# A change to a kernel

A Trainium2 kernel in raw Bass. Each change is traced through the code before it is run; then its result is given, and at the end why.

## The inputs

From the reference program:

~~~python
D_MODEL = 1024
BATCH = 1
SEQ = 512
DEPTH = 2
GRID_W = 64
CTX_LEN = 256
N_EVEN = (DEPTH + 1) // 2
N_ODD = DEPTH // 2
RNN_WIDTH = D_MODEL // 2
LRU_HEADS = 8
LRU_HEAD_DIM = RNN_WIDTH // LRU_HEADS
LRU_CONV = 4
LRU_C = 8.0
LRU_A_MIN = 0.9
LRU_A_MAX = 0.999
HYENA_WIDTH = D_MODEL // 2
HYENA_ORDER = 2
HYENA_SHORT_CONV = 3
FILTER_EMB = 33
FILTER_HIDDEN = 64
HYENA_DECAY_TARGET = 1e-2
HYENA_FAST_PCT = 0.3
HYENA_SLOW_PCT = 1.5
HYENA_SHIFT = 0.05
IN_WIDTH = 2 * RNN_WIDTH + (HYENA_ORDER + 1) * HYENA_WIDTH
CONF_KERNEL = 31
N_EXPERTS = 16
EC_CAPACITY = 2
EXPERT_FF = 1024
N_MOD = 6
EPS = 1e-6
DEPTH_2 = 1
N_MIXERS = 4
MIX_WIDTH = 256
HEAD_DIM = 64
N_HEADS = 4
NORM_EPS = 1e-6
NEG_INF = -1e30
GDN_CONV = 4
GDN_CHUNK = 64
SG_CHUNK = 128
SG_GROUPS = 4
SG_GROUP_DIM = MIX_WIDTH // SG_GROUPS
RWKV_DECAY_RANK = 64
RWKV_A_RANK = 64
RWKV_GN_EPS = 64e-5
RW_WIDTH = 3 * MIX_WIDTH + RWKV_DECAY_RANK + RWKV_A_RANK
NSA_KV_DIM = HEAD_DIM
NSA_CMP_LEN = 32
NSA_SEL_BLOCK = 64
def setup_inputs(seed=0):
    out = dict(first_inputs(seed))
    for name, value in second_inputs(seed + 1).items():
        if name != "x":
            out[name + "_2"] = value
    return out
def setup_inputs(seed=0):
    import zlib
    import numpy as np
    out = dict(_drawn_inputs(seed))
    spreads = {}
    factors = {'conv_a_b': 2.772,
     'lru_br': 51.932,
     'lru_bi': 27.395,
     'conv_b_b': 6.671,
     'filt_freq': 2.904,
     'cf_b1': 8.0,
     'cf_dw_b': 7.293,
     'cf_ln_b': 8.0,
     'cf_b2': 8.0,
     'sg_ln_gain_2': 4.685,
     'sg_ln_bias_2': 32.819,
     'sg_b_s_2': 3.004,
     'rw_w_up_2': 3.293,
     'rw_a0_2': 5.545,
     'rw_k_k_2': 136.26,
     'rw_k_a_2': 3.283,
     'rw_gn_bias_2': 8.0,
     'nsa_cmp_pos_2': 4.99,
     'gdn_norm_2': 2.736,
     'rw_gn_gain_2': 2.978}
    for name, (base, spread) in spreads.items():
        noise = np.random.default_rng([zlib.crc32(name.encode()), seed]).standard_normal(out[name].shape)
        drawn = base * np.exp(spread * noise) if base else spread * noise
        out[name] = jnp.asarray(drawn.astype(out[name].dtype))
    for name, factor in factors.items():
        out[name] = (out[name] * factor).astype(out[name].dtype)
    return out
~~~

## The kernel

This version passes the check below. Parts that the changes do not touch are left out, as marked.

~~~python
import itertools
import math
import numpy as np
import concourse.bass as bass
from concourse import mybir
F32 = mybir.dt.float32
ALU = mybir.AluOpType
ACT = mybir.ActivationFunctionType
AXX = mybir.AxisListType.X
P = 128
T = 512
D = 1024
KD = D // P
NT = T // P
TC = 256
NE = 16
NPAIR = NE // 2
# ... lines 18 to 25 left out
EPS = 1e-6
# ... lines 27 to 44 left out
       ("rw_k_k_2", 2), ("rw_k_a_2", 2), ("rw_r_k_2", 2), ("rw_gn_gain_2", 2), ("rw_gn_bias_2", 2),
       ("final_gain_2", 8), ("c", 8), ("c_ctx", 8),
       ("gdn_norm_2", 1), ("filt_b1", 1), ("filt_b2", 1), ("filt_freq0", 1), ("filt_freq1", 1),
       ("gdn_a_log_2", 1), ("gdn_dt_bias_2", 1)]
VOFF, _n = {}, 0
for _name, _w in VEC:
# ... lines 51 to 60 stand in the diff
    _n += _w
NCONST = _n
NFIRST = COFF["blk1"]
def shape_constants():
    c = np.zeros((P, NCONST), np.float32)
    p = np.arange(P)[:, None]
# ... lines 67 to 69 left out
    put("ident", np.eye(P))
    put("ones", np.ones((P, P)))
    put("blk1", (p // 64 == np.arange(P)[None, :] // 64) * 1.0)
    put("i64", (p % 64 == t64) * 1.0)
    put("strict", (p % 64 < t64) * 1.0)
    put("incl", (p % 64 <= t64) * 1.0)
# ... lines 76 to 97 left out
    put("tril", (p <= np.arange(P)[None, :]) * 1.0)
    put("sign", (-1.0) ** np.arange(P)[None, :])
    put("signs", (-1.0) ** p)
    put("strip", (p == 32 * np.arange(4)[None, :]) * 1.0)
    put("strip16", (p == 32 * np.arange(4)[None, :] + 16) * 1.0)
    put("eps16", np.where(p % 32 < 16, EPS, EPS * EPS))
# ... lines 104 to 135 left out
class Kernel:
    def __init__(self, nc, a, known):
# ... lines 138 to 141 left out
        self.C = sb("consts", [P, NCONST])
        self.X = sb("residual", [P, KD, T])
        self.H = sb("normed", [P, KD, T])
        self.R = sb("rms", [P, T])
        self.SQ = sb("squares", [P, 2, T])
# ... lines 147 to 151 left out
        self.RS = [self.R, self.SQ[:, 0, :]]
# ... lines 153 to 156 left out
        self.bank = [nc.alloc_psum_tensor(f"bank{i}", [P, 512], F32) for i in range(8)]
# ... lines 158 to 163 left out
    def up(self, sem, name=None, step=1):
        s = self.sem(sem)
        self.count[sem] += step
        if name is not None:
            assert name not in self.counted, name
            self.counted[name] = (sem, self.count[sem])
        return s, step
    def at(self, name):
        sem, value = self.known[name] if self.known else ("vector", 1)
        return self.sem(sem), value
    def vec(self, ins, name=None):
        ins.then_inc(*self.up("vector", name))
        self.nc.vector.wait_ge(self.sems["vector"], self.count["vector"])
    def act(self, ins, name=None):
        ins.then_inc(*self.up("scalar", name))
        self.nc.scalar.wait_ge(self.sems["scalar"], self.count["scalar"])
    def mm(self, out, lhsT, rhs, start=True, stop=True):
        return self.nc.tensor.matmul(out, lhsT, rhs, start=start, stop=stop, skip_group_check=True)
    def turn(self, out, in_, n=P):
        return self.nc.tensor.transpose(out, in_, self.con("ident", 0, n, 0, n))
# ... lines 184 to 188 left out
    def vector_of(self, name, i=0, n=1, parts=P):
        o = VOFF[name] + i
        return self.V[0:parts, o:o + n]
    def con(self, name, i=0, n=None, p0=0, p1=P):
        o = COFF[name] + i
        return self.C[p0:p1, o:o + (n if n is not None else dict(CONST)[name] - i)]
# ... lines 195 to 206 left out
def fm3(ap, n):
    return ap.rearrange("p (n t) -> p n t", n=n)
# ... lines 209 to 229 left out
def strips_tensor(k, name, c, kd, src, b):
    t = k.nc.tensor
    t.wait_ge(*k.at(f"{name}.sq{c}"))
    for g in range(4):
        ins = k.mm(k.bank[b][32 * g:32 * g + 32, 0:P], k.con("ones", 0, 32), src[:, g * P:(g + 1) * P], c == 0, c == kd - 1)
    ins.then_inc(*k.up("tensor", f"{name}.sum{c}"))
def square_scalar(k, name, c, dst, src, ready, scale=1.0):
    k.nc.scalar.wait_ge(*k.at(ready))
    k.act(k.nc.scalar.activation(dst, src, ACT.Square, scale=scale), f"{name}.sq{c}")
def root_table_scalar(k):
    k.act(k.nc.scalar.activation(k.SM[:, 63:64], k.con("ones", 0, 1), ACT.Sqrt))
def strips_vector(k, name, kd, b, i=0, eps=EPS):
    v, r = k.nc.vector, k.RT[:, i, :]
    v.wait_ge(*k.at(f"{name}.sum{kd - 1}"))
    k.vec(v.tensor_scalar(r, k.bank[b][:, 0:P], 1.0 / D, eps, ALU.mult, ALU.add), f"{name}.mean")
    v.wait_ge(*k.at(f"{name}.root"))
    k.vec(v.reciprocal(r, r))
    apart_vector(k, name, i)
def apart_vector(k, name, i=0, rows=None, strip="strip"):
    rows = k.RT[:, i, :] if rows is None else rows
    k.vec(k.nc.vector.tensor_tensor(fm3(k.RS[i][:, :], 4), rows.unsqueeze(1).broadcast_to([P, 4, P]),
                                    k.con(strip).unsqueeze(2).broadcast_to([P, 4, P]), ALU.mult), f"{name}.strips")
def strips_scalar(k, name, i=0):
    r = k.RT[:, i, :]
    k.nc.scalar.wait_ge(*k.at(f"{name}.mean"))
    k.act(k.nc.scalar.activation(r, r, ACT.Sqrt), f"{name}.root")
def spread_tensor(k, name, b, i=0):
    t = k.nc.tensor
    t.wait_ge(*k.at(f"{name}.strips"))
    k.mm(k.bank[b][:, :], k.con("ones"), k.RS[i][:, :]).then_inc(*k.up("tensor", f"{name}.spread"))
def modulated_vector(k, name, norm, b, src, slot, dst):
    v = k.nc.vector
    v.wait_ge(*k.at(f"{norm}.spread"))
# ... lines 263 to 274 stand in the diff
def modulate_scalar(k, name, shift, dst):
    for c in range(KD):
        k.nc.scalar.wait_ge(*k.at(f"{name}.scaled{c}"))
        k.act(k.nc.scalar.activation(dst(c), dst(c), ACT.Identity, bias=shift(c)), f"{name}.shifted{c}")
def gain_vector(k, slot, norm, off, layer, scale_chunk, r=0):
    v = k.nc.vector
    k.vec(v.tensor_scalar(k.GA[:, slot, :], k.MOD[:, layer, scale_chunk:scale_chunk + 8, r], 1.0, None, ALU.add))
    k.vec(v.tensor_tensor(k.GA[:, slot, :], k.GA[:, slot, :], k.vector_of(norm, off, 8), ALU.mult))
def project_sync(k, name, sources, free=(None, None)):
    all_steps(project_steps(k, name, sources, free))
def project_steps(k, name, sources, free=(None, None)):
    p = k.nc.sync
    for i, src in enumerate(sources):
# ... lines 288 to 362 left out
def pair_scalar(k, f, name, i):
    k.nc.scalar.wait_ge(*k.at(f"{name}.a{i}"))
    k.act(k.nc.scalar.copy(f.u[:, 1 + i % 2, :], k.bank[f.banks[i % 2][0]][:, LOW]), f"{name}.p{i}")
# ... lines 366 to 380 left out
def pair_vector(k, f, name, i, gate, last, between=None):
    v = k.nc.vector
    a, b = (k.bank[n] for n in f.banks[i % 2])
    x0, x1, u = k.X[:, 2 * i, :], k.X[:, 2 * i + 1, :], f.u[:, 0, :]
    def add(x, y, e, done=None):
# ... lines 386 to 413 left out
def dwconv_vector(k, dst, src, n, wname, w0, stride, ntap, lead, bname=None, b0=0, name=None):
# ... lines 415 to 429 left out
def softplus_ratio_vector(k, name, tmp, tmp2, tmp3):
# ... lines 431 to 433 left out
    k.vec(v.reciprocal(tmp2, tmp2))
# ... lines 435 to 440 left out
        k.vec(v.scalar_tensor_tensor(out=tmp3, in0=tmp3, scalar=1.0 / d, in1=tmp2, op0=ALU.add, op1=ALU.mult))
    k.vec(v.scalar_tensor_tensor(out=tmp, in0=tmp3, scalar=1.0, in1=tmp, op0=ALU.add, op1=ALU.mult))
    k.vec(v.tensor_scalar(x, x, 0.0, None, ALU.max))
    k.vec(v.scalar_tensor_tensor(out=x, in0=tmp, scalar=2.0, in1=x, op0=ALU.mult, op1=ALU.add), f"{name}.softplus")
# ... lines 445 to 451 left out
def adaln_sync(k, wm, lo, hi, free=()):
    p, slots = k.nc.sync, wm.shape[1]
    for n in range(lo, hi):
# ... lines 455 to 459 left out
        src = k.a["w_mod"][layer].rearrange("(k p) c -> k p c", p=P)[j % KD][:, (j // KD) * 2048:(j // KD + 1) * 2048]
        p.dma_start(wm[:, (n - lo) % slots, :], src).then_inc(*k.up(f"wm{lo}_{(n - lo) % slots}", f"ad.w{n}", 16))
# ... lines 462 to 482 left out
        ins = k.turn(k.bank[4 + g % 2][:, j * P:(j + 1) * P], rows[:, j * P:(j + 1) * P])
# ... lines 484 to 506 left out
def steps_of(n):
    for _ in range(n):
        yield
class Filters:
    def __init__(self, at):
# ... lines 512 to 515 left out
        self.back = at.sb("hidden_back", [P, T // 2])
# ... lines 517 to 520 left out
        self.parts = at.sb("filt_parts", [P, 4, 2, RW])
        self.folded = at.sb("dft_folded", [P, 2, 2 * T])
        self.edge = at.sb("filt_edge", [1, RW])
class Mixer:
    def __init__(self, k):
        at = Place(k.nc, k.base)
# ... lines 527 to 543 left out
        top = Place(k.nc, (k.nc.sbuf_usable_end - 4 * (KD * TC + TC)) // 32 * 32)
        self.xc = top.sb("ctx", [P, KD, TC])
        self.rc = top.sb("ctx_rms", [P, TC])
        self.ra = k.SQ[:, :, :].rearrange("p s (c t) -> p (s c) t", c=2)
        self.wm = k.X[:, :, :].rearrange("p (s c) t -> p s (c t)", s=2)
def filter_loads(k, m):
# ... lines 550 to 556 left out
    s.dma_start(k.C[:, 0:NFIRST], a["consts"][:, 0:NFIRST]).then_inc(*k.up("consts", "consts", 16))
def data_loads(k, m):
# ... lines 559 to 561 left out
    s.dma_start(k.X[:, :, :], a["x_fm"].rearrange("p (k t) -> p k t", k=KD)).then_inc(*k.up("x_in", "x.in", 16))
# ... lines 563 to 572 left out
def zeros_tensor(k, m, count):
    for _ in range(count):
        k.mm(k.bank[7][:, :], m.gw[:, 0, :], m.gw[:, 4:8, :].rearrange("p a b -> p (a b)"))
def opening_tensor(k, m, f, first, second):
# ... lines 577 to 583 left out
    filter_hidden_tensor(k, f, 1)
    next(first)
    zeros_tensor(k, m, 3)
    next(first)
    zeros_tensor(k, m, 1)
    taps = taps_tensor(k, f, 0)
# ... lines 590 to 606 stand in the diff
        next(second)
# ... lines 608 to 620 stand in the diff
            t.wait_ge(*k.at("sp.kept0.8"))
        cols = slice(n * P, (n + 1) * P)
        if n == 0:
            k.mm(bank[6 + o][0:1, :], f.hid[:, 1, 0:1], f.w3[:, 2 * o, :])
        for q, left in enumerate((f.hid[:, 1, cols], f.back[:, cols])):
            k.mm(bank[q][:, :], left, f.both[:, :])
# ... lines 627 to 629 left out
def bins_tensor(k, f, o):
    t, bank = k.nc.tensor, k.bank
    t.wait_ge(*k.at(f"sp.parts{o}.1"))
    for j in range(9):
# ... lines 634 to 636 left out
        if j < 8:
            part = f.parts[:, (0, 1, 2, 3)[j // 2], :, :]
            for n in range(2):
                ins = k.mm(b[:, :], f.folded[:, n, j * P:(j + 1) * P], part[:, n, :], n == 0, n == 1 and j >= 2)
            if j < 2:
                ins = k.mm(b[:, :], k.con("sign", 0, P, 0, 1), f.edge[:, :], False, True)
        else:
            for n in range(2):
                k.mm(b[0:1, :], k.con("signs"), f.parts[:, 0, n, :], n == 0, False)
            ins = k.mm(b[0:1, :], k.con("ones", 0, 1, 0, 1), f.edge[:, :], False, True)
        ins.then_inc(*k.up("tensor", f"sp.bins{o}.{j}"))
        yield
def sine_vector(k, ps, layer, dst, name):
    v, f = k.nc.vector, k.vector_of(f"filt_freq{layer}", parts=FHID)
    k.vec(v.tensor_scalar(dst, ps, k.vector_of(f"filt_b{layer + 1}", parts=FHID), f, ALU.add, ALU.mult))
    q = k.SQ[0:FHID, 0, :]
# ... lines 653 to 655 left out
    k.vec(v.scalar_tensor_tensor(out=dst, in0=q, scalar=-c1, in1=dst, op0=ALU.mult, op1=ALU.add))
    k.vec(v.scalar_tensor_tensor(out=dst, in0=q, scalar=-(2 * math.pi - c1), in1=dst, op0=ALU.mult, op1=ALU.add))
    k.vec(v.tensor_scalar(dst, dst, 3.1415925, -3.1415925, ALU.min, ALU.max), name)
def opening_vector(k, m, f):
    v, bank, SPL = k.nc.vector, k.bank, k.SPL
# ... lines 661 to 664 left out
    k.vec(v.memset(f.hid[FHID:FHID + 1, 1, :], 1.0), "sp.ones")
# ... lines 666 to 674 left out
    v.wait_ge(*k.at("sp.sin1"))
    k.vec(v.tensor_copy(f.back[:, 0:1], f.hid[:, 1, T // 2:T // 2 + 1]))
    k.vec(v.tensor_copy(f.back[:, 1:T // 2], f.hid[:, 1, T - 1:T // 2:-1]), "sp.back")
    softplus_vector(k, "rate", SPL[:, 0, :], SPL[:, 1, :], SPL[:, 2, :], k.SM[:, 0:8])
    k.vec(v.tensor_scalar(SPL[:, 1, :], SPL[:, 0, :], -0.5 * LRU_C, None, ALU.mult))
    k.vec(v.tensor_scalar(SPL[:, 2, :], SPL[:, 0, :], -LRU_C, None, ALU.mult), "rate")
# ... lines 681 to 707 stand in the diff
    k.vec(v.tensor_tensor(f.w3[:, 2 * o + 1, :], f.w3[:, 2 * o, :], f.w3[:, 2 * o + 1, :], ALU.subtract), f"sp.both{o}")
def taps_vector(k, f, o):
    v, bank, q, parts = k.nc.vector, k.bank, f.q, f.parts
    for n in range(2):
        v.wait_ge(*k.at(f"sp.taps{o}.{n}"))
        for i in range(4):
# ... lines 714 to 717 left out
        k.vec(v.tensor_tensor(parts[:, 0, n, :], q[:, 0, :], q[:, 1, :], ALU.add))
        k.vec(v.tensor_tensor(parts[:, 1, n, :], q[:, 0, :], q[:, 1, :], ALU.subtract))
        k.vec(v.tensor_tensor(parts[:, 2, n, :], q[:, 2, :], q[:, 3, :], ALU.subtract))
        k.vec(v.tensor_tensor(parts[:, 3, n, :], q[:, 2, :], q[:, 3, :], ALU.add), f"sp.parts{o}.{n}" if n else None)
        if n == 0:
            k.vec(v.tensor_tensor(parts[0:1, 0, 0, :], bank[6 + o][0:1, :], f.win[0:1, 0, :], ALU.mult), f"sp.row{o}")
            k.vec(v.tensor_copy(parts[0:1, 1, 0, :], parts[0:1, 0, 0, :]))
            k.vec(v.tensor_copy(parts[0:1, 3, 0, :], q[0:1, 3, :]))
            k.vec(v.tensor_copy(f.edge[:, :], q[0:1, 1, :]))
        yield
def scaled_vector(k, name, c, src, slot, r, dst):
    k.vec(k.nc.vector.scalar_tensor_tensor(out=dst, in0=src, scalar=k.GA[:, slot, c:c + 1], in1=r, op0=ALU.mult, op1=ALU.mult),
          f"{name}.scaled{c}")
def opening_scalar(k, m, f):
# ... lines 732 to 742 left out
    k.act(s.activation(f.hid[0:FHID, 1, :], f.hid[0:FHID, 1, :], ACT.Sin), "sp.sin1")
    softplus_scalar(k, "rate", k.SPL[:, 0, :], k.SPL[:, 1, :])
    s.wait_ge(*k.at("consts"))
    root_table_scalar(k)
    s.wait_ge(*k.at("ctx.in"))
    squares_scalar(k, "rc", lambda c: m.xc[:, c, :], range(KD), TC)
# ... lines 749 to 757 stand in the diff
        if j >= 4:
            c = j - 4
            s.wait_ge(*k.at(f"mc.scaled{c}"))
            k.act(s.activation(m.xc[:, c, :], m.xc[:, c, :], ACT.Identity, bias=k.MOD[:, 0, c, 1:2]), f"mc.shifted{c}")
            s.wait_ge(*k.at(f"mx.scaled{c}"))
            k.act(s.activation(k.H[:, c, :], k.H[:, c, :], ACT.Identity, bias=k.MOD[:, 0, c, 0:1]), f"mx.shifted{c}")
def squares_scalar(k, name, src, chunks, n):
    s = k.nc.scalar
    for c in chunks:
# ... lines 767 to 775 stand in the diff
    if j == 0:
        k.act(s.copy(m.kf[:, o, 8, :], ps[:, :]))
    parts = P if j < 8 else 1
    k.act(s.copy(m.kf[0:parts, o, j, :], ps[0:parts, :]), f"sp.kept{o}.{j}")
UNIT_AFTER = {4: 3, 5: 4, 6: 5, 8: 6, 10: 7}
BLOCKS = [*range(KR, 2 * KR), *range(2 * KR, 20), *range(KR)]
# ... lines 782 to 791 left out
        ins = k.mm(k.bank[b][:, :], k.W[:, n % 2, c, :], k.H[:, c, :], c == 0, c == KD - 1)
    ins.then_inc(*k.up("tensor", f"in{n}.mm"))
def ctx_block_tensor(k, m, n):
# ... lines 795 to 798 left out
    for c in range(KD):
        ins = k.mm(k.bank[6][:, 0:TC], k.W[:, n % 2, c, :], m.xc[:, c, :], c == 0, c == KD - 1)
    ins.then_inc(*k.up("tensor", f"cc{n}.mm"))
def unit_of(m, u):
    c, ctx = u % KR, u < KR
    n = TC if ctx else T
    x = m.ra[:, c, :] if ctx else m.pr[:, KR + c, :]
    return c, n, x, m.slot[:, u % 2, :, :, 0:n], m.tmp[:, u % 2, :, 0:n]
def unit_tensor(k, m, u):
    t, bank = k.nc.tensor, k.bank
    c, n, x, _, _ = unit_of(m, u)
# ... lines 810 to 815 left out
def unit_scalar(k, m, u):
    s, bank = k.nc.scalar, k.bank
# ... lines 818 to 829 left out
    for d in range(2):
        k.act(s.activation(q[:, d, 2, :], q[:, d, 0, :], ACT.Sqrt, scale=-1.0), f"lu{u}.root{d}")
def unit_vector(k, m, u, d):
# ... lines 833 to 835 left out
    v.wait_ge(*k.at(f"lu{u}.root{d}"))
    k.vec(v.scalar_tensor_tensor(out=s, in0=a, scalar=1.0, in1=s, op0=ALU.add, op1=ALU.mult))
    k.vec(v.scalar_tensor_tensor(out=h, in0=a, scalar=1.0, in1=h, op0=ALU.add, op1=ALU.mult))
# ... lines 839 to 856 left out
    t, bank = k.nc.tensor, k.bank
# ... lines 858 to 868 left out
def hyena_turn_scalar(k, m, o):
    k.nc.scalar.wait_ge(*k.at(f"hy{o}.turned"))
    k.nc.scalar.wait_ge(*k.at("lu7.done"))
    for q in range(4):
        k.act(k.nc.scalar.copy(m.zt[:, q, :], k.bank[q][:, :]), f"hy{o}.time{q}")
def hyena_bins_tensor(k, m, o):
    t, bank = k.nc.tensor, k.bank
# ... lines 876 to 885 left out
def hyena_products_vector(k, m, o):
    v, bank, kf, sd = k.nc.vector, k.bank, m.kf, m.sd
    q0, q1 = k.SQ[:, 0, :], k.SQ[:, 1, :]
# ... lines 889 to 899 left out
def hyena_back_tensor(k, m, o):
    t, bank = k.nc.tensor, k.bank
    t.wait_ge(*k.at("hy.idft"))
    t.wait_ge(*k.at(f"hy{o}.product{NT - 1}"))
    for c in range(KR):
        for q in range(2):
            for j in range(NT):
                ins = k.mm(bank[c][:, q * TC:(q + 1) * TC], m.sd[:, q, j, c * P:(c + 1) * P], m.inv[:, NT * q + j, :],
                           j == 0, j == NT - 1)
        ins.then_inc(*k.up("tensor", f"hy{o}.back{c}"))
def hyena_out_vector(k, m, o, c):
    v, z, b = k.nc.vector, m.pr[:, 8 + c, :], k.bank[c]
    front, back = z[:, 0:T // 2], z[:, T - 1:T // 2 - 1:-1]
    bias = k.vector_of("filt_bias", 4 * o + c)
    v.wait_ge(*k.at(f"hy{o}.back{c}"))
    k.vec(v.scalar_tensor_tensor(out=front, in0=front, scalar=bias, in1=b[:, 0:TC], op0=ALU.mult, op1=ALU.add))
    k.vec(v.scalar_tensor_tensor(out=back, in0=back, scalar=bias, in1=b[:, 0:TC], op0=ALU.mult, op1=ALU.add))
    k.vec(v.tensor_tensor(front, front, b[:, TC:T], ALU.add))
    k.vec(v.tensor_tensor(back, back, b[:, TC:T], ALU.subtract))
# ... lines 919 to 935 left out
        ins = k.mm(k.bank[4 + i % 4][:, :], out_weights(k, m, i % 3)[:, c, :], m.pr[:, 4 + c, :], c == 0, c == KD - 1)
# ... lines 937 to 956 left out
def out_vector(k, m, experts):
# ... lines 958 to 960 left out
    for i in range(KD):
        v.wait_ge(*k.at(f"wo.mm{i}"))
        k.vec(v.scalar_tensor_tensor(out=k.X[:, i, :], in0=k.bank[4 + i % 4][:, :], scalar=k.MOD[:, 0, 16 + i, 0:1],
                                     in1=k.X[:, i, :], op0=ALU.mult, op1=ALU.add), f"wo.out{i}")
ROWS_BEHIND = (5, 7, 9, 11, 13, 14, 15)
ROWS_WITH = {7: 1, 9: 1, 11: 1, 13: 1, 15: 1, 16: 1, 17: 2, 18: 1}
def mixer0_sync(k, m, experts):
    p, a = k.nc.sync, k.a
    all_steps(adaln_sync(k, m.filters.wm, 0, KD))
    rows = adaln_sync(k, m.filters.wm, KD, 2 * KD, [f"ad.row{n}" for n in (6, 7, 5)])
    for _ in range(3):
# ... lines 972 to 977 left out
    all_steps(rows)
# ... lines 979 to 982 left out
    p.wait_ge(*k.at(f"mx.scaled{KD - 1}"))
    next(rows)
    next(rows)
    p.dma_start(k.C[:, NFIRST:], a["consts"][:, NFIRST:]).then_inc(*k.up("consts_more", "consts.more", 16))
    for n in range(2, 20):
        block_sync(k, n)
        for _ in range(ROWS_WITH.get(n, 0)):
            next(rows)
    all_steps(rows)
    p.wait_ge(*k.at(f"ad.row{NEARLY - 1}"))
    p.dma_start(k.X[:, :, :], a["x_fm"].rearrange("p (k t) -> p k t", k=KD)).then_inc(*k.up("x_in", "x.again", 16))
    out_sync(k, m, experts)
def mixer0_tensor(k, m, experts):
# ... lines 996 to 999 left out
    t.wait_ge(*k.at(f"mx.shifted{KD - 1}"))
# ... lines 1001 to 1003 left out
    for n in range(KR):
        ctx_block_tensor(k, m, n)
        block_tensor(k, n, 7, f"cx.conv{n - 1}" if n else "sp.row1")
        if n == 1:
            all_steps(bins_tensor(k, m.filters, 1))
        if n:
            unit_tensor(k, m, n - 1)
        else:
            all_steps(second)
# ... lines 1013 to 1032 left out
def mixer0_vector(k, m, experts):
# ... lines 1034 to 1037 left out
    for n in range(KR):
        v.wait_ge(*k.at(f"cc{n}.mm"))
        dwconv_vector(k, m.ra[:, n, :], k.bank[6][:, 0:TC], TC, "conv_a_w", n, KR, 4, 1, "conv_a_b", n,
# ... lines 1041 to 1068 left out
    all_steps(rows)
# ... lines 1070 to 1079 left out
def mixer0_scalar(k, m):
# ... lines 1081 to 1093 left out
    for c in range(KD):
        square_scalar(k, "e0.n", c, k.H[:, c, :], k.X[:, c, :], f"wo.out{c}")
# ... lines 1096 to 1098 left out
class Experts:
    def __init__(self, k, layer):
        L, at = f"_{layer}", Place(k.nc, k.base)
        self.layer, self.name = layer, f"e{layer}"
        ring = at.sb("experts" + L, [P, NRING - 2, 4, FF])
        self.ht = at.sb("h_tm" + L, [P, NT, D])
# ... lines 1105 to 1108 left out
        self.mx = at.sb("max8" + L, [NE, 8])
        self.pm = at.sb("pick" + L, [P, NT, 2, CAP])
        self.pt, self.tok = k.R, k.mrow
# ... lines 1112 to 1114 left out
        self.yy = at.sb("y" + L, [P, D])
# ... lines 1116 to 1130 left out
        self.hs = k.SQ
        up = [(i, q, e, j) for i in range(NPAIR) for e in range(2) for j in range(2) for q in (1, 3)]
        down = [(i, 2, f, j) for i in range(NPAIR) for f in range(2) for j in range(2)]
        self.order = sorted(up + down, key=lambda x: x[0])
        self.unit = {x: n for n, x in enumerate(self.order)}
# ... lines 1136 to 1146 left out
        src = k.a["exp_w2"][m.layer].rearrange("i f j p (k c) -> i f j p k c", k=4)[i, e, j]
    else:
        src = k.a[f"exp_w{q}"][m.layer].rearrange("e j p (k f) -> e j p k f", k=4)[2 * i + e, j]
# ... lines 1150 to 1176 left out
def router_vector(k, m):
# ... lines 1178 to 1182 left out
    shift = k.MOD[:, m.layer, 24:24 + KD, 0].unsqueeze(2).broadcast_to([P, KD, NE])
    k.vec(v.tensor_tensor(m.rg[:, 0:KD, 0:NE], m.rt[:, :, :], shift, ALU.mult))
    k.vec(v.tensor_reduce(m.sh[:, :], m.rg[:, 0:KD, 0:NE].rearrange("p k e -> p e k"), AXX, ALU.add))
    k.vec(v.tensor_tensor(m.rg[:, 0:KD, 0:NE], m.rt[:, :, :], k.GA[:, 2, :].unsqueeze(2).broadcast_to([P, KD, NE]), ALU.mult),
          f"{m.name}.gains")
def route_sums_tensor(k, m, c, squares):
# ... lines 1189 to 1192 left out
    for left, src in ((m.rg[:, c, :], k.X[:, c, :]), (m.rg[:, KD, :], squares)):
# ... lines 1194 to 1196 left out
    if c == 0:
        ins = k.mm(b[:, P:P + NE], k.con("ones"), m.sh[:, :], False, True)
    ins.then_inc(*k.up("tensor", f"{m.name}.n.sum{c}"))
def route_tensor(k, m):
    t, bank, name = k.nc.tensor, k.bank, m.name
# ... lines 1202 to 1208 left out
        ins = k.turn(bank[2][0:NE, n * P:(n + 1) * P], m.pb[:, n, :])
# ... lines 1210 to 1213 left out
    for q, r in enumerate(("chosen", "ranks")):
# ... lines 1215 to 1220 left out
def tokens_tensor(k, m, n):
    t = k.nc.tensor
    for h in range(2):
        if n >= 2:
            t.wait_ge(*k.at(f"{m.name}.ht{n - 2}.{h}"))
        for c in range(4):
            ins = k.turn(k.bank[4 + (2 * n + h) % 4][:, c * P:(c + 1) * P], k.X[:, 4 * h + c, n * P:(n + 1) * P])
        ins.then_inc(*k.up("tensor", f"{m.name}.h_tm{n}.{h}"))
def route_scalar(k, m):
    s, bank, name = k.nc.scalar, k.bank, m.name
    s.wait_ge(*k.at(f"{name}.mean"))
    k.act(s.activation(m.rs[:, :], m.rs[:, :], ACT.Sqrt), f"{name}.root")
    k.act(s.activation(k.SM[:, 62:63], k.con("ones", 0, 1), ACT.Exp))
# ... lines 1234 to 1241 left out
def route_vector(k, m):
    v, bank, name, SM = k.nc.vector, k.bank, m.name, k.SM
    v.wait_ge(*k.at(f"{name}.n.sum{KD - 1}"))
# ... lines 1245 to 1248 left out
    k.vec(v.tensor_scalar(m.rs[:, :], lg[:, :, NE], 1.0 / D, EPS, ALU.mult, ALU.add), f"{name}.mean")
    v.wait_ge(*k.at(f"{name}.root"))
    k.vec(v.reciprocal(m.rs[:, :], m.rs[:, :]))
    k.vec(v.tensor_tensor(pr, lg[:, :, 0:NE], m.rs[:, :].unsqueeze(2).broadcast_to([P, NT, NE]), ALU.mult))
    k.vec(v.tensor_tensor(pr, pr, m.raw[:, P:P + NE].unsqueeze(1).broadcast_to([P, NT, NE]), ALU.add))
    k.vec(v.tensor_reduce(SM[:, 0:NT], pr, AXX, ALU.max))
    k.vec(v.tensor_tensor(pr, pr, SM[:, 0:NT].unsqueeze(2).broadcast_to([P, NT, NE]), ALU.subtract), f"{name}.centred")
# ... lines 1256 to 1258 left out
    k.vec(v.reciprocal(SM[:, 8:8 + NT], SM[:, 8:8 + NT]))
    k.vec(v.tensor_tensor(pr, pr, SM[:, 8:8 + NT].unsqueeze(2).broadcast_to([P, NT, NE]), ALU.mult), f"{name}.softmax")
    v.wait_ge(*k.at(f"{name}.probs"))
    wk = m.wk
    for r in range(CAP // 8):
        left = wk[:, r % 2, :] if r else bank[2][0:NE, :]
        k.vec(v.max(m.mx[:, :], left))
        k.vec(v.match_replace(wk[:, (r + 1) % 2, :], m.mx[:, :], left, -1.0))
# ... lines 1267 to 1279 left out
def pick_vector(k, m, i):
    iota = k.con("iota", 0, CAP).unsqueeze(1).unsqueeze(1).broadcast_to([P, NT, 2, CAP])
    so = m.sl[:, :, 2 * i:2 * i + 2].unsqueeze(3).broadcast_to([P, NT, 2, CAP])
# ... lines 1283 to 1287 left out
        ins = k.mm(b[:, 0:NE + 1], picked(m, i)[:, n, :, :].rearrange("p e c -> p (e c)"), m.told[:, n, :], n == 0, n == NT - 1)
    ins.then_inc(*k.up("tensor", f"{m.name}.found{i}"))
def places_vector(k, m, i):
# ... lines 1291 to 1295 left out
    for e, r in enumerate(HALVES):
# ... lines 1297 to 1358 left out
    t, bank = k.nc.tensor, k.bank
    t.wait_ge(*k.at(f"{m.name}.hs{i}.{e}"))
    for c in range(4):
        ins = k.turn(bank[2 + e][:, c * P:(c + 1) * P], m.hs[:, e, c * P:(c + 1) * P])
    ins.then_inc(*k.up("tensor", f"{m.name}.hidden{i}.{e}"))
def hidden_scalar(k, m, i, e):
    k.nc.scalar.wait_ge(*k.at(f"{m.name}.hidden{i}.{e}"))
    k.act(k.nc.scalar.copy(m.hst[:, e, :, :], fm3(k.bank[2 + e][:, :], 4)), f"{m.name}.hst{i}.{e}")
def scatter_bank(k, i, c):
    return k.bank[4 + c % (4 if i == NPAIR - 1 else 2)]
def scatter_tensor(k, m, i, chunks=range(KD)):
    t, back = k.nc.tensor, 4 if i == NPAIR - 1 else 2
    t.wait_ge(*k.at(f"{m.name}.pt{i}"))
    for c in chunks:
        t.wait_ge(*k.at(f"{m.name}.yy{i}.{c}"))
        if c >= back:
            t.wait_ge(*k.at(f"{m.name}.add{i}.{c - back}"))
        k.mm(scatter_bank(k, i, c)[:, :], m.yy[:, c * P:(c + 1) * P], m.pt[:, :]).then_inc(
            *k.up("tensor", f"{m.name}.scatter{i}.{c}"))
def scatter_vector(k, m, i, chunks=range(KD)):
    v = k.nc.vector
    for c in chunks:
        v.wait_ge(*k.at(f"{m.name}.scatter{i}.{c}"))
        k.vec(v.scalar_tensor_tensor(out=k.X[:, c, :], in0=scatter_bank(k, i, c)[:, :], scalar=k.MOD[:, m.layer, 40 + c, 0:1],
                                     in1=k.X[:, c, :], op0=ALU.mult, op1=ALU.add), f"{m.name}.add{i}.{c}")
# ... lines 1384 to 1403 left out
def down_scalar(k, m, i, f):
    k.nc.scalar.wait_ge(*k.at(f"{m.name}.down{i}.{f}.1"))
    k.act(k.nc.scalar.copy(m.yy[:, 512 * f:512 * f + 512], k.bank[f][:, :]))
    for c in range(4 * f, 4 * f + 4):
        k.here_as(f"{m.name}.yy{i}.{c}", "scalar")
def down_part_scalar(k, m, i, f, g):
    o = 512 * f + 256 * g
    k.nc.scalar.wait_ge(*k.at(f"{m.name}.down{i}.{f}.1.{g}"))
    k.act(k.nc.scalar.copy(m.yy[:, o:o + 256], k.bank[1 + g][:, 0:256]))
# ... lines 1413 to 1415 left out
    t, bank = k.nc.tensor, k.bank
# ... lines 1417 to 1508 left out
        at = Place(k.nc, k.base)
# ... lines 1510 to 1515 left out
def mixer1_sync(k, m, experts):
    rows, slots = adaln_sync(k, m.wm, NEARLY, len(ROWS)), m.wm.shape[1]
    for i, _ in enumerate(project_steps(k, "c1", [k.blocks("cf_w1", c + KD * q) for c in range(KD) for q in range(2)])):
# ... lines 1519 to 1522 left out
    all_steps(rows)
# ... lines 1524 to 1531 left out
    all_steps(blocks)
def mixer1_tensor(k, m, experts):
    t, bank = k.nc.tensor, k.bank
# ... lines 1535 to 1542 left out
    for _ in range(KD):
# ... lines 1544 to 1561 left out
    pairs_tensor(k, m.fast, "c2", k.H, KD // 2, squares, "cf.ready", lambda: all_steps(rows))
    squares(KD // 2)
    fence(k, "layer1", "tensor")
def mixer1_scalar(k, m):
# ... lines 1566 to 1580 left out
    for c in range(KD):
        k.act(s.activation(k.X[:, c, :], k.X[:, c, :], ACT.Identity, bias=k.SM[:, c:c + 1]), f"cf.raised{c}")
    root_table_scalar(k)
    for i in range(1, KD // 2 + 1):
        if i < KD // 2:
            pair_scalar(k, m.fast, "c2", i)
        for c in (2 * i - 2, 2 * i - 1):
            square_scalar(k, "e1.n", c, m.y[:, c, :], k.X[:, c, :], f"c2.out{c}")
    fence(k, "layer1", "scalar")
def mixer1_vector(k, m, experts):
    v, bank, u, gs = k.nc.vector, k.bank, m.u, m.gs
    gain_vector(k, 0, "norm1_g", 8, 1, 8)
    strips_vector(k, "c0", KD, 3)
    modulated_vector(k, "c0", "c0", 2, lambda c: k.X[:, c, :], 0, lambda c: k.H[:, c, :])
# ... lines 1595 to 1610 left out
    v.wait_ge(*k.at(f"cm.sum{KD - 1}"))
    k.vec(v.tensor_scalar(k.RT[:, 0, :], bank[3][:, 0:P], -1.0 / D, None, ALU.mult))
    apart_vector(k, "cm")
    rows_vector(k, 4, m.rows)
    v.wait_ge(*k.at("cm.spread"))
# ... lines 1616 to 1618 left out
    v.wait_ge(*k.at("cn.spread"))
# ... lines 1620 to 1637 left out
        at = Place(k.nc, k.base)
# ... lines 1639 to 1654 left out
        self.at, self.til, self.qt, self.aq, self.kh = (d.sb("delta_" + n, [P, 4, T]) for n in ("at", "til", "qt", "aq", "kh"))
        self.bv, self.aak, self.ark, self.vv, self.kv = (d.sb("delta_" + n, [P, 2, T]) for n in ("bv", "aak", "ark", "v", "kv"))
        self.lam = d.sb("delta_lam", [P, 4, NCH])
        self.z3, self.up = self.ys[:, 4, :], self.ys[:, 5, 0:256]
# ... lines 1659 to 1689 left out
    t, H = k.nc.tensor, k.H
# ... lines 1691 to 1724 left out
def fast_scalar(k, m):
    s, early = k.nc.scalar, early_scalar(k, m)
    s.wait_ge(*k.at("small.mm"))
    k.act(s.copy(m.sl[:, :], k.bank[6][0:96, :]), "small.raw")
    for i in range(1, NPAIRS):
# ... lines 1730 to 1733 left out
        k.act(s.copy(m.fu[:, 1 + i % 2, :], a[:, LOW]), f"w2.p{i}")
        next(early, None)
        s.wait_ge(*k.at(f"w2.c{i}"))
        k.act(s.copy(m.pj[:, 2 * i, LOW], a[:, LOW]), f"w2.c11.{i}")
# ... lines 1738 to 1746 left out
def fast_vector(k, m):
    v, H, ft, early = k.nc.vector, k.H, m.ft, early_vector(k, m)
# ... lines 1749 to 1759 left out
    for i in range(1, NPAIRS):
# ... lines 1761 to 1772 left out
        k.vec(v.tensor_tensor(rows[:, T // 2:3 * (T // 2)].rearrange("p (q t) -> p q t", q=2),
                              b[:, :].rearrange("p (q t) -> p q t", q=2), u2.unsqueeze(1).broadcast_to([P, 2, T // 2]), ALU.add),
              f"w2.out{i}")
def early_vector(k, m):
    v, PJ, SL, SM = k.nc.vector, m.pj, m.sl, k.SM
    x, t1, t2, t3, lw = SL[0:4, :], m.vv[0:4, 0, :], m.vv[0:4, 1, :], m.kv[0:4, 0, :], m.kv[:, 1, :]
    k.vec(v.tensor_scalar(x, x, k.vector_of("gdn_dt_bias_2", parts=4), None, ALU.add), "gdt.in")
# ... lines 1780 to 1787 left out
    k.vec(v.tensor_tensor_scan(t1, k.con("reset", p1=4), x, 0.0, ALU.mult, ALU.add))
# ... lines 1789 to 1800 left out
        k.vec(v.scalar_tensor_tensor(out=y, in0=lw, scalar=k.vector_of("rw_mu_2", c), in1=y, op0=ALU.mult, op1=ALU.add),
              f"rw.mixed{c}")
        if c % 2 or c == 6:
            yield
def early_scalar(k, m):
# ... lines 1806 to 1809 left out
    k.act(s.activation(SM[0:4, 0:1], k.vector_of("gdn_a_log_2", parts=4), ACT.Exp))
# ... lines 1811 to 1865 left out
        ins = k.mm(b[:, :], w[:, c, :], k.H[:, c, :], c == 0, c == KD - 1)
# ... lines 1867 to 1871 left out
    t, H, a, b = k.nc.tensor, k.H, k.bank[3], k.bank[7]
# ... lines 1873 to 1995 left out
    v, H, t = k.nc.vector, k.H, g.t
# ... lines 1997 to 2018 left out
def head_sums_tensor(k, name, after, src, b):
    k.nc.tensor.wait_ge(*k.at(after))
    k.mm(k.bank[b][:, :], k.con("blk1"), src).then_inc(*k.up("tensor", name))
    yield
def head_strips_tensor(k, m, name, i, after, src, b, last):
# ... lines 2024 to 2026 left out
        ins = k.mm(k.bank[b][32 * g:32 * g + 32, 0:P], m.heads[:, 32 * i:32 * i + 32], src[:, g * P:(g + 1) * P], i == 0, last)
    if last:
        ins.then_inc(*k.up("tensor", f"{name}.strips"))
def head_mean_vector(k, name, b, scale, eps, rt):
    k.nc.vector.wait_ge(*k.at(f"{name}.strips"))
    k.vec(k.nc.vector.tensor_scalar(rt, k.bank[b][:, 0:P], scale, eps, ALU.mult, ALU.add), f"{name}.mean")
def head_root_scalar(k, name, rt):
    k.nc.scalar.wait_ge(*k.at(f"{name}.mean"))
    k.act(k.nc.scalar.activation(rt, rt, ACT.Sqrt), f"{name}.root")
def head_root_vector(k, m, name, rt, rs):
    v = k.nc.vector
    v.wait_ge(*k.at(f"{name}.root"))
# ... lines 2039 to 2041 left out
def head_spread_tensor(k, m, name, i, rs, b):
    k.nc.tensor.wait_ge(*k.at(f"{name}.roots"))
    k.mm(k.bank[b][:, :], m.heads[:, (i + 1) * P:(i + 2) * P], rs).then_inc(*k.up("tensor", f"{name}.spread{i}"))
def head_square_scalar(k, name, after, dst, src, scale=1.0):
    k.nc.scalar.wait_ge(*k.at(after))
    k.act(k.nc.scalar.activation(dst, src, ACT.Square, scale=scale), name)
def head_centre_vector(k, name, i, x, b):
    v = k.nc.vector
    v.wait_ge(*k.at(f"{name}.sum{i}"))
    k.vec(v.scalar_tensor_tensor(out=x, in0=k.bank[b][:, :], scalar=-1.0 / HD, in1=x, op0=ALU.mult, op1=ALU.add),
          f"{name}.centred{i}")
def head_scaled_vector(k, name, i, x, gain, b):
    v = k.nc.vector
    v.wait_ge(*k.at(f"{name}.spread{i}"))
    k.vec(v.scalar_tensor_tensor(out=x, in0=x, scalar=gain, in1=k.bank[b][:, :], op0=ALU.mult, op1=ALU.mult), f"{name}.scaled{i}")
# ... lines 2057 to 2062 left out
def to_rows_tensor(k, name, b, src, dst=HALVES):
# ... lines 2064 to 2074 left out
def gdn_prepare_tensor(k, m, filler):
    t, bank, PJ, SL = k.nc.tensor, k.bank, m.pj, m.sl
# ... lines 2077 to 2090 left out
    for p in range(2):
# ... lines 2092 to 2094 left out
        k.mm(bank[1][:, :], k.con("selb", p * P, P, 32, 36), SL[32:36, :]).then_inc(*k.up("tensor", f"gp{p}.spread"))
        yield
        yield
        for _ in range(5 - 2 * p):
# ... lines 2099 to 2126 left out
        for _ in range(5 - 2 * p):
# ... lines 2128 to 2132 left out
def gdn_prepare_vector(k, m):
    v, bank, PJ, SL, SM = k.nc.vector, k.bank, m.pj, m.sl, k.SM
# ... lines 2135 to 2147 left out
    for p in range(2):
        q, key, val = PJ[:, p, :], PJ[:, 2 + p, :], PJ[:, 4 + p, :]
        yield
        v.wait_ge(*k.at(f"gp{p}.spread"))
        k.vec(v.tensor_copy(B, bank[0][:, :]))
        k.vec(v.tensor_copy(BB, bank[1][:, :]))
        k.vec(v.tensor_tensor(fm3(E, NCH), fm3(B, NCH), k.con("i64").unsqueeze(1).broadcast_to([P, NCH, CH]), ALU.mult))
# ... lines 2155 to 2162 left out
        k.vec(v.scalar_tensor_tensor(out=m.til[:, p, :], in0=key, scalar=-1.0, in1=B, op0=ALU.mult, op1=ALU.mult))
# ... lines 2164 to 2171 left out
        k.vec(v.scalar_tensor_tensor(out=E, in0=E, scalar=-1.0, in1=BB, op0=ALU.mult, op1=ALU.mult))
# ... lines 2173 to 2208 left out
    t, bank, PJ = k.nc.tensor, k.bank, m.pj
# ... lines 2210 to 2243 left out
    s, bank, PJ = k.nc.scalar, k.bank, m.pj
# ... lines 2245 to 2270 left out
def rwkv_prepare_vector(k, m):
    v, bank, PJ = k.nc.vector, k.bank, m.pj
# ... lines 2273 to 2276 left out
    for p in range(2):
# ... lines 2278 to 2284 left out
        v.wait_ge(*k.at(f"rp.spread{p}"))
        k.vec(v.scalar_tensor_tensor(out=kk, in0=key, scalar=k.vector_of("rw_k_k_2", p), in1=bank[6][:, :], op0=ALU.mult, op1=ALU.mult))
        k.vec(v.tensor_scalar(e, aa, 1.0, k.vector_of("rw_k_a_2", p), ALU.subtract, ALU.mult))
        k.vec(v.scalar_tensor_tensor(out=key, in0=e, scalar=1.0, in1=key, op0=ALU.add, op1=ALU.mult))
        k.vec(v.tensor_tensor(aa, aa, kk, ALU.mult))
        k.vec(v.scalar_tensor_tensor(out=e, in0=r, scalar=k.vector_of("rw_r_k_2", p), in1=key, op0=ALU.mult, op1=ALU.mult),
              f"rp{p}.rk")
# ... lines 2292 to 2590 left out
UNITS = [(n // 2, n % 2, 2 * (n % 3)) for n in range(2 * NT)]
# ... lines 2592 to 2675 left out
def scores_tensor(k, m, n):
    t, bank = k.nc.tensor, k.bank
    c, hp, _ = UNITS[n]
    n1, n2, _ = blocks_of(m, c)
# ... lines 2680 to 2687 left out
    for e, r in enumerate(HALVES):
        _, b, o = score_banks(k, n, e)
# ... lines 2690 to 2938 left out
def two_sums_tensor(k, e, c):
# ... lines 2940 to 2943 left out
    ins.then_inc(*k.up("tensor", f"n1.sum{c}"))
def two_norms_vector(k):
    v, bank, r = k.nc.vector, k.bank, k.RT[:, 0, :]
    v.wait_ge(*k.at(f"n1.sum{KD - 1}"))
    k.vec(v.tensor_scalar(r, bank[3][:, 0:P], 1.0 / D, k.con("eps16"), ALU.mult, ALU.add), "n1.mean")
    v.wait_ge(*k.at("n1.root"))
# ... lines 2950 to 2952 left out
    v.wait_ge(*k.at("n2.spread"))
# ... lines 2954 to 2956 left out
def small_vector(k, m):
# ... lines 2958 to 2960 left out
    v.wait_ge(*k.at("n1.spread"))
# ... lines 2962 to 2964 left out
def second_vector(k, m):
# ... lines 2966 to 2991 left out
    v.wait_ge(*k.at("n3.spread"))
# ... lines 2993 to 2995 left out
def build(nc, a, known):
# ... lines 2997 to 3032 left out
    for c in range(KD):
        p.wait_ge(*k.at(f"n3.out{c}"))
        p.dma_start(out[:, c, :], k.X[:, c, :]).then_inc(*k.up("out", f"stored{c}", 16))
# ... lines 3036 to 3114 left out
~~~

## The check

Each version is built for the chip and then run in the instruction-level simulator with its race detector on. The run must end, and the outputs must be finite and agree with the reference within bounds. A version can fail by a data race, a semaphore race, a deadlock, NaN or inf, wrong values, a read of memory that it has not written, or a refusal by the build. The simulator fills memory that was never written with NaN and refuses most reads of bytes that still belong to an earlier tile.

## Change 1, to the kernel above

~~~diff
--- before.py
+++ after.py
@@ -51,10 +51,10 @@
     VOFF[_name] = _n
     _n += _w
 NVEC = _n
-CONST = [("ident", 128), ("ones", 128), ("sign", 128), ("signs", 1), ("blk1", 128), ("i64", 64), ("strict", 64), ("incl", 64),
+CONST = [("ident", 128), ("ones", 128), ("sign", 128), ("signs", 1), ("strip", 4), ("blk1", 128), ("i64", 64), ("strict", 64), ("incl", 64),
          ("level", LEVELS * 64), ("reset", 512), ("sela", 256), ("selb", 256),
          ("iota", 128), ("dist", 512), ("distw", 384), ("cdist", 4 * 32), ("cseen", 4),
-         ("tril", 128), ("strip", 4), ("strip16", 4), ("eps16", 1)]
+         ("tril", 128), ("strip16", 4), ("eps16", 1)]
 COFF, _n = {}, 0
 for _name, _w in CONST:
     COFF[_name] = _n
@@ -263,12 +263,20 @@
     for c in range(KD):
         k.vec(v.scalar_tensor_tensor(out=dst(c), in0=src(c), scalar=k.GA[:, slot, c:c + 1], in1=k.bank[b][:, :],
                                      op0=ALU.mult, op1=ALU.mult), f"{name}.scaled{c}")
-def rms_tensor(k, name, kd, n, b=7):
-    for c in range(kd):
+def rms_tensor(k, name, groups, b):
+    for c in range(KD):
         k.nc.tensor.wait_ge(*k.at(f"{name}.sq{c}"))
-        k.mm(k.bank[b][:, 0:n], k.con("ones"), k.SQ[:, c % 2, 0:n], c == 0, c == kd - 1).then_inc(
-            *k.up("tensor", f"{name}.sum{c}"))
-        yield
+        groups_tensor(k, name, c, groups, k.SQ[:, c % 2, :], b)
+        yield
+def groups_tensor(k, name, c, groups, src, b):
+    for g in range(groups):
+        ins = k.mm(k.bank[b][32 * g:32 * g + 32, 0:P], k.con("ones", 0, 32), src[:, g * P:(g + 1) * P], c == 0, c == KD - 1)
+    ins.then_inc(*k.up("tensor", f"{name}.sum{c}"))
+def groups_spread_tensor(k, name, groups, b):
+    parts = 32 * groups
+    k.nc.tensor.wait_ge(*k.at(f"{name}.strips"))
+    k.mm(k.bank[b][:, 0:groups * P], k.con("ones", p1=parts), k.R[0:parts, 0:groups * P]).then_inc(
+        *k.up("tensor", f"{name}.spread"))
 def all_steps(stream):
     for _ in stream:
         pass
@@ -590,17 +598,19 @@
     next(taps)
     next(first)
     t.wait_ge(*k.at("consts"))
-    all_steps(rms_tensor(k, "rc", KD, TC, 7))
+    all_steps(rms_tensor(k, "rc", 2, 7))
     next(first)
     all_steps(taps)
+    groups_spread_tensor(k, "rc", 2, 7)
     t.wait_ge(*k.at("sp.row0"))
-    for c, _ in enumerate(rms_tensor(k, "rx", KD, T, 6)):
+    for c, _ in enumerate(rms_tensor(k, "rx", 4, 6)):
         if c in (1, 4, 7):
             next(first)
     t.wait_ge(*k.at("sp.folded"))
     for j, _ in enumerate(bins_tensor(k, f, 0)):
         if j == 1:
             all_steps(first)
+            groups_spread_tensor(k, "rx", 4, 6)
         if j in (3, 5, 7, 8):
             next(second)
     for _ in taps_tensor(k, f, 1):
@@ -608,13 +618,13 @@
         next(second)
 def constants_tensor(k, b, count):
     for _ in range(count):
-        k.mm(k.bank[b][:, 0:NFIRST - 1], k.con("ones"), k.C[:, 0:NFIRST - 1])
+        k.mm(k.bank[b][:, 0:384], k.con("ones"), k.C[:, 0:384])
 def taps_tensor(k, f, o):
     t, bank = k.nc.tensor, k.bank
     for n in range(2):
         t.wait_ge(*k.at(f"sp.both{o}"))
-        if n == 0 and o == 0:
-            t.wait_ge(*k.at("sp.back"))
+        if n == 0:
+            t.wait_ge(*k.at("rc.rms" if o else "sp.back"))
         if n:
             t.wait_ge(*k.at(f"sp.windowed{o}.{n - 1}"))
         elif o:
@@ -681,27 +691,33 @@
     v.wait_ge(*k.at("sp.win"))
     taps = taps_vector(k, f, 0)
     next(taps)
-    mean_vector(k, "rc", KD, TC, m.rc, 7)
+    mean_vector(k, "rc", 2, m.rc[0:64, 0:P], 7)
     all_steps(taps)
-    inverse_vector(k, "rc", TC, m.rc)
-    mean_vector(k, "rx", KD, T, k.R, 6)
+    inverse_vector(k, "rc", 2, m.rc[0:64, 0:P])
+    mean_vector(k, "rx", 4, m.rc[:, P:2 * P], 6)
     rows_vector(k, 0, k.mrow)
-    inverse_vector(k, "rx", T, k.R)
+    v.wait_ge(*k.at("rc.spread"))
+    inverse_vector(k, "rx", 4, m.rc[:, P:2 * P])
     mods_vector(k, 0)
     both_vector(k, f, 1)
     gain_vector(k, 0, "norm1_g", 0, 0, 8)
     gain_vector(k, 1, "norm1_g", 0, 0, 8, 1)
+    v.wait_ge(*k.at("rc.rms"))
+    v.wait_ge(*k.at("rx.spread"))
     for c in range(KD):
         scaled_vector(k, "mc", c, m.xc[:, c, :], 1, m.rc[:, :], m.xc[:, c, :])
-        scaled_vector(k, "mx", c, k.X[:, c, :], 0, k.R[:, :], k.H[:, c, :])
+        scaled_vector(k, "mx", c, k.X[:, c, :], 0, bank[6][:, :], k.H[:, c, :])
     all_steps(taps_vector(k, f, 1))
-def mean_vector(k, name, kd, n, r, b):
+def mean_vector(k, name, groups, r, b):
     v = k.nc.vector
-    v.wait_ge(*k.at(f"{name}.sum{kd - 1}"))
-    k.vec(v.tensor_scalar(r[:, 0:n], k.bank[b][:, 0:n], 1.0 / D, EPS, ALU.mult, ALU.add), f"{name}.mean")
-def inverse_vector(k, name, n, r):
-    k.nc.vector.wait_ge(*k.at(f"{name}.root"))
-    k.vec(k.nc.vector.reciprocal(r[:, 0:n], r[:, 0:n]), f"{name}.rms")
+    v.wait_ge(*k.at(f"{name}.sum{KD - 1}"))
+    k.vec(v.tensor_scalar(r, k.bank[b][0:32 * groups, 0:P], 1.0 / D, EPS, ALU.mult, ALU.add), f"{name}.mean")
+def inverse_vector(k, name, groups, r):
+    v, parts = k.nc.vector, 32 * groups
+    v.wait_ge(*k.at(f"{name}.root"))
+    k.vec(v.reciprocal(r, r))
+    k.vec(v.tensor_tensor(fm3(k.R[0:parts, 0:groups * P], groups), r.unsqueeze(1).broadcast_to([parts, groups, P]),
+                          k.con("strip", 0, groups, 0, parts).unsqueeze(2).broadcast_to([parts, groups, P]), ALU.mult), f"{name}.strips")
 def both_vector(k, f, o):
     v = k.nc.vector
     k.vec(v.tensor_tensor(f.both[:, :], f.w3[:, 2 * o, :], f.w3[:, 2 * o + 1, :], ALU.add))
@@ -749,9 +765,12 @@
     s.wait_ge(*k.at("x.in"))
     s.wait_ge(*k.at(f"rc.sum{KD - 1}"))
     squares_scalar(k, "rx", lambda c: k.X[:, c, :], range(3), T)
-    root_scalar(k, "rc", TC, m.rc)
+    root_scalar(k, "rc", m.rc[0:64, 0:P])
     squares_scalar(k, "rx", lambda c: k.X[:, c, :], range(3, KD), T)
-    root_scalar(k, "rx", T, k.R)
+    root_scalar(k, "rx", m.rc[:, P:2 * P])
+    s.wait_ge(*k.at("rc.spread"))
+    s.wait_ge(*k.at("rx.strips"))
+    k.act(s.copy(m.rc[:, :], k.bank[7][:, 0:TC]), "rc.rms")
     for j in range(KD + 4):
         if j < 9:
             kept_scalar(k, m, 0, j)
@@ -767,9 +786,9 @@
         if c >= 2:
             s.wait_ge(*k.at(f"{name}.sum{c - 2}"))
         k.act(s.activation(k.SQ[:, c % 2, 0:n], src(c), ACT.Square), f"{name}.sq{c}")
-def root_scalar(k, name, n, r):
+def root_scalar(k, name, r):
     k.nc.scalar.wait_ge(*k.at(f"{name}.mean"))
-    k.act(k.nc.scalar.activation(r[:, 0:n], r[:, 0:n], ACT.Sqrt), f"{name}.root")
+    k.act(k.nc.scalar.activation(r, r, ACT.Sqrt), f"{name}.root")
 def kept_scalar(k, m, o, j):
     s, ps = k.nc.scalar, k.bank[j % 4]
     s.wait_ge(*k.at(f"sp.bins{o}.{j}"))
~~~

### Trace

1. The hunks in order:
- CONST: `("strip", 4)` moves from the tail to before `blk1`. Touches COFF and NFIRST.
- `rms_tensor`: one full matmul per chunk becomes `groups` matmuls into 32-partition strips, columns 0:128. `groups_spread_tensor` is new; it reads `k.R` and writes `groups*P` columns of a bank.
- `opening_tensor`: rc with 2 groups in bank 7, rx with 4 groups in bank 6. An rc spread stands after `all_steps(taps)`, before the rx sums; an rx spread stands at j == 1 of the bins.
- `constants_tensor`: width fixed at 384. `taps_tensor`: o = 1 waits on `rc.rms`.
- `opening_vector`: means go into `m.rc[0:64, 0:P]` and `m.rc[:, P:2*P]`; strips go into `k.R`; mx now reads bank 6.
- `mean_vector`, `inverse_vector`: new shapes, and a product with `strip`.
- `opening_scalar`: roots on the new slices, plus a copy from bank 7 to `m.rc`, named `rc.rms`.
- `root_scalar`: loses its width argument.

2. Constants. The old order gives ident 0, ones 128, sign 256, signs 384, blk1 385, so NFIRST was 385 and NFIRST-1 = 384. In the new order strip is at 385..388 and blk1 at 389, so NFIRST = 389. The literal 384 equals the old width. Does `strip` arrive before its new early use? `k.C[:, 0:NFIRST]` carries it under `consts`, and `put("strip", ...)` goes by name. The strips on Vector follow `rc.root`. Scalar produces that after `s.wait_ge(*k.at("consts"))`, so the load has landed. Closed.

3. Strip sums. For rc, g = 0, 1 write bank 7 partitions 0..31 and 32..63, columns 0..127, from `SQ[:, c%2, 0:128]` and `[128:256]`; TC = 256 covers these exactly. For rx, g = 0..3 reach 512 columns. `start` is c == 0 for each g. Does the second g's start clear the first's bits? The Trainium skill's PSUM page puts the zero region at bank × written quadrants, so each g clears only its own quadrant. Closed. `ins.then_inc` sits on the last g. The tensor-engine page says matmuls complete in program order, so that increment covers all of the groups.

4. Shapes. `m.rc[0:64, 0:P]` is [64,128], and `bank[7][0:64, 0:P]` matches it. `fm3(k.R[0:64, 0:256], 2)` is [64,2,128]; the row broadcast and the strip broadcast are both [64,2,128]. In rx everything is [128,4,128]. The spread contracts over 64 or 128 partitions: row 32g of strip g is the only nonzero one, so each column block g receives its own row. The two spreads produce 256 and 512 columns, each within one bank. The values would be right.

5. Reuse of `k.R`. rx strips overwrite what the rc spread reads. Vector has `v.wait_ge(*k.at("rc.spread"))` before `inverse_vector(k, "rx", ...)`. Closed. The scalar copy over all of `m.rc` waits on `rc.spread` and `rx.strips`, and both are past the last Vector reads of the row slices. Closed.

6. Does the new rc spread on Tensor wait on something that needs later Tensor work? The new Tensor order is:
 - `all_steps(rms_tensor(k, "rc", 2, 7))`
 - `next(first)`, `all_steps(taps)`
 - `groups_spread_tensor(k, "rc", 2, 7)`, which begins `wait_ge(*k.at(f"{name}.strips"))`
 - wait on `sp.row0`, then `rms_tensor(k, "rx", 4, 6)`, which produces `rx.sum0` .. `rx.sum7`.

 `rc.strips` comes from Vector's `inverse_vector(k, "rc", ...)`, whose first line is `v.wait_ge(*k.at(f"{name}.root"))`, that is `rc.root`.

7. `rc.root` comes from Scalar. The Scalar order is: wait `x.in`, wait `rc.sum7`, `squares_scalar(k, "rx", ..., range(3), T)`, then `root_scalar(k, "rc", m.rc[0:64, 0:P])`. Run by hand:
 - c = 0: no wait, writes `SQ[:, 0]`, `rx.sq0`.
 - c = 1: no wait, writes `SQ[:, 1]`, `rx.sq1`.
 - c = 2: `if c >= 2: s.wait_ge(*k.at(f"{name}.sum{c - 2}"))` waits on `rx.sum0`.

 `rx.sum0` is incremented by `groups_tensor` at c = 0 of the rx sums, which Tensor issues only after the rc spread.

8. Could the shared counter let the wait pass early? `up` numbers each name by the running count on `tensor`. `rx.sum0` therefore has a value above that of `rc.spread`, which is itself not incremented before `rc.strips`. All Tensor increments ahead of the spread sum to less than the awaited value. The count stops there, so the wait at c = 2 cannot be met.

9. The cycle: Tensor at `rc.strips` → Vector at `rc.root` → Scalar at `rx.sum0` → Tensor behind the spread. Each engine takes its stream in order and a wait holds what follows. Before the change nothing between the rc and rx sums waited on the rc inverse: Tensor produced `rx.sum0` after `sp.row0`, and Scalar went on. `sp.row0` comes from Vector's `all_steps(taps)`, ahead of the inverse, so that order was free of the cycle. No omitted line lies between the quoted steps of Scalar or Tensor here.

10. Could Vector reach the inverse wait in the first place? `mean_vector(k, "rc", ...)` needs `rc.sum7`, which is produced. `all_steps(taps)` needs the n = 1 tap matmuls, which stand before the spread on Tensor. So Vector arrives at `rc.root` and stops, on every schedule.

11. The remaining places. `taps_tensor` o = 1 waits on `rc.rms` before it writes bank 7 row 0, which protects the scalar copy's read. The rx spread stands at j == 1 of the bins: `rx.strips` needs `rx.root`, whose squares need rx sums already issued by then. Vector's intervening `rows_vector` takes rows from `first`, and `all_steps(first)` precedes the spread. mx reads bank 6 after waiting on `rx.spread`; o = 0 used bank 6 row 0 only before `sp.row0`. No earlier fault appears here.

12. The strip arithmetic, the shapes and the buffer reuse stand up. The placement of the rc spread ahead of the rx sums closes a three-engine cycle through the third rx square. It does not depend on timing and comes before any output exists. The forecast is a deadlock in the opening.

Verdict before the run: it deadlocks (chance of passing: 3 in 100).

### Result

The version deadlocked.

~~~text
DeadlockException: Deadlock detected!
simulate(): machine quiescent with 12 timeline(s) still parked — deadlock:
  Core 0: ACT waits for PE, PE waits for DVE, DVE waits for ACT.
  Core 0: ACT is stuck at I-4394 (Activation, kernel.py:788): tensor (Sem102) is 17 and must be >= 19. PE I-6618 (Matmult, kernel.py:181) would add 1, but PE is stuck at it; 987 more instructions would add to it.
  Core 0: PE is stuck at I-6618 (Matmult, kernel.py:181): vector (Sem101) is 59 and must be >= 61. DVE I-288 (Reciprocal, kernel.py:718) would add 1, but DVE is stuck at it; 1663 more instructions would add to it.
  Core 0: DVE is stuck at I-288 (Reciprocal, kernel.py:718): scalar (Sem105) is 18 and must be >= 20. ACT I-4394 (Activation, kernel.py:788) would add 1, but ACT is stuck at it; 759 more instructions would add to it.
  Core 0: PL is stuck at I-14747 (EventSemaphore): e0.rows0 (Sem139) is 0 and must be >= 16. ACT I-4777 (DMACopy, kernel.py:1260) would add 16, but comes 247 instructions after I-4394, where ACT is stuck.
  Core 0: SP is stuck at I-14792 (DMACopy, kernel.py:469): tensor (Sem102) is 17 and must be >= 25. PE I-6618 (Matmult, kernel.py:181) would add 1, but PE is stuck at it; 987 more instru
~~~

## Trying a fix

Steps 7 to 9 found it: ACT at I-4394 needs tensor 19 (`rx.sum0`), PE at I-6618, the rc spread, needs vector 61 (`rc.strips`), DVE needs scalar 20 (`rc.root`). The spread must follow `rx.sum0`; after the rx loop, no square waits behind it.

~~~diff
--- before.py
+++ after.py
@@ -602,9 +602,9 @@
     next(first)
     all_steps(taps)
-    groups_spread_tensor(k, "rc", 2, 7)
     t.wait_ge(*k.at("sp.row0"))
     for c, _ in enumerate(rms_tensor(k, "rx", 4, 6)):
         if c in (1, 4, 7):
             next(first)
+    groups_spread_tensor(k, "rc", 2, 7)
     t.wait_ge(*k.at("sp.folded"))
     for j, _ in enumerate(bins_tensor(k, f, 0)):
~~~

Scalar gets every `rx.sum` it needs, reaches the rc root, and Vector then supplies `rc.strips`. Bank 7 and `k.R` stay untouched by the rx sums, and Vector still waits on `rc.spread` before it rewrites `k.R`. No increment is added or lost. The left-out steps of `first` might use bank 7, though they likely stay in other banks. A race or wrong value hidden by the deadlock is the larger remaining risk. Chance of passing: 87 in 100.

The patched version passed the check.

The patched version passed, though it was not run on a chip. The patch cures the fault: each rx sum that an rx square waits for is now issued ahead of the rc spread. It keeps the whole change and gives up only the chance to issue that spread among the rx sums. Any place in the loop after `rx.sum0` would also avoid the cycle. The forecast's word on bank 7 and the steps of `first` was a guess at left-out lines, and the run showed no fault there. "no square waits behind it" holds for the rx squares.

## Why change 1 failed

The rule comes from the code and is confirmed by the message: each engine takes its stream in order, so nothing behind an unmet wait is issued.

Before change 1 PE had no rc spread, so no PE wait ahead of the rx sums depended on the rc inverse.

A chip would hang too: the Trainium skill's page on debugging hangs lists unsatisfiable semaphore waits as a cause (not run on a chip).

The trace in hindsight. The forecast was right, by the right cause: steps 7 and 9 decided it. One detail of step 9 is wrong by the printed code: `taps_vector` makes `sp.row0` in its n = 0 pass, before the `yield` that ends that pass, so Vector produces it in `next(taps)` and not in `all_steps(taps)` (unless the left-out lines 714 to 717 hold a further `yield`). Either call stands ahead of the inverse, so the conclusion of step 9 holds. Its last sentence holds only for the lines of `opening_tensor` and `opening_scalar` themselves: the bodies of `first` and `taps`, which Tensor runs between the quoted steps, are partly left out. The message shows that PE got past them to the spread. Step 8 rested on the running count, and the message bears it out. Step 11 leaned on left-out lines for `rows_vector`; the failing run never got that far, but the patched version keeps those lines and passed. Step 10's claim that Vector arrives at the root wait is settled by the message.

To carry over. When a new instruction that waits on another engine's result is put into an engine's stream, list every wait of that result's producers and every wait that stands ahead of them in their own streams, and follow those back in the same way. Include buffer-reuse waits such as `sum{c - 2}` for the two-slot squares, and check that nothing they need is issued behind the new instruction.
